# A change to a kernel

A Trainium2 kernel in raw Bass. Each change is traced through the code before it is run; then its result is given, and at the end why.

## The inputs

From the reference program:

~~~python
D_MODEL = 1024
BATCH = 1
SEQ = 512
DEPTH = 2
N_A_LAYERS = DEPTH // 2
N_B_LAYERS = DEPTH - N_A_LAYERS
EPS = 1e-6
CHUNK = 128
A_WIDTH = 2 * D_MODEL
A_GROUP_WIDTH = 256
A_GROUPS = A_WIDTH // A_GROUP_WIDTH
HEAD_DIM = 128
DILATED_GROUPS = ((128, 1), (512, 4), (2048, 16))
N_GROUPS = len(DILATED_GROUPS)
Q_HEADS_PER_GROUP = D_MODEL // HEAD_DIM
KV_HEADS_PER_GROUP = 2
Q_PER_KV = Q_HEADS_PER_GROUP // KV_HEADS_PER_GROUP
N_Q_HEADS = N_GROUPS * Q_HEADS_PER_GROUP
N_KV_HEADS = N_GROUPS * KV_HEADS_PER_GROUP
B_WIDTH = Q_HEADS_PER_GROUP * HEAD_DIM
BAND = 128
DEPTH_2 = 1
CHUNK_2 = 64
LEFT_CHUNKS = 8
BAND_2 = (LEFT_CHUNKS + 1) * CHUNK_2
N_HEADS = 8
HEAD_DIM_2 = 64
D_ATTN = N_HEADS * HEAD_DIM_2
REL_CLIP = 128
D_CONV = 512
CONV_WIDTH = 31
N_BRANCH = 2
D_IN = 3 * D_ATTN + 2 * D_CONV + N_BRANCH * D_MODEL
D_FF = 2816
_drawn_inputs = setup_inputs
def setup_inputs(seed=0):
    out = dict(first_inputs(seed))
    for name, value in second_inputs(seed + 1).items():
        if name != "x":
            out[name + "_2"] = value
    return out
def setup_inputs(seed=0):
    import zlib
    import numpy as np
    out = dict(_drawn_inputs(seed))
    spreads = {}
    factors = {'a_ada_b': 7.431,
     'a_norm_g': 3.946,
     'a_sgu_g': 8.0,
     'a_b_spatial': 8.0,
     'kv_ada_b': 8.0,
     'kv_norm_g': 8.0,
     'k_norm_g': 8.0,
     'b_ada_b': 8.0,
     'b_norm_g': 8.0,
     'b_q_norm_g': 8.0,
     'conv_glu_bias_2': 200.0,
     'conv_ln_b_2': 200.0,
     'ffn2_norm_post_2': 29.016,
     'ffn1_norm_pre_2': 8.0,
     'ffn1_w_gate_2': 3.333,
     'ffn1_w_up_2': 3.123,
     'ffn1_w_down_2': 3.135,
     'ffn1_norm_post_2': 8.0,
     'mix_norm_pre_2': 8.0,
     'gate_bias_2': 8.0,
     'rel_table_2': 8.0,
     'w_attn_out_2': 3.715,
     'conv_dw_b_2': 64.0,
     'conv_ln_g_2': 64.0,
     'mix_norm_post_2': 29.482,
     'ffn2_norm_pre_2': 8.0}
    for name, (base, spread) in spreads.items():
        noise = np.random.default_rng([zlib.crc32(name.encode()), seed]).standard_normal(out[name].shape)
        drawn = base * np.exp(spread * noise) if base else spread * noise
        out[name] = __import__('jax').numpy.asarray(drawn.astype(out[name].dtype))
    for name, factor in factors.items():
        out[name] = (out[name] * factor).astype(out[name].dtype)
    return out
~~~

## The kernel

This version passes the check below. Parts that the changes do not touch are left out, as marked.

~~~python
from contextlib import ExitStack
import numpy as np
import concourse.bass as bass
from concourse import mybir
ALU = mybir.AluOpType
ACT = mybir.ActivationFunctionType
AX = mybir.AxisListType.X
F32 = mybir.dt.float32
F32R = mybir.dt.float32r
P = 128
D = 1024
KD = D // P
T = 512
TT = T // P
EPS = 1e-6
AW = 2048
AG = 8
AN = AW // P
NQ = 8
# ... lines 20 to 28 left out
CT = 4
REL = 257
SLOT = 16 * P
MASKED = -1e30
PHASES = [("v", 8, 16), ("uz", 16, 32), ("ao", 8, 8), ("kv", 6, 12), ("qz", 16, 32), ("bo", 4, 8),
# ... lines 34 to 36 left out
C0, T0 = {}, {}
_c = _t = 0
for _name, _nc, _nt in PHASES:
    C0[_name], T0[_name] = _c, _t
    _c, _t = _c + _nc, _t + _nt
TILES_END = {name: T0[name] + nt for name, _, nt in PHASES}
# ... lines 43 to 53 left out
class Chain:
    def __init__(self, eng, sem):
        self.eng, self.sem, self.base, self.n, self.i, self.per = eng, sem, 0, 0, None, 0
    def done(self, ins):
        ins.then_inc(self.sem, 1)
        self.n += 1
        at = self.base + self.n
        self.eng.wait_ge(self.sem, at if self.i is None else self.i * self.per + at)
    def enter(self, i, per):
        self.base, self.n, self.i, self.per = self.base + self.n, 0, i, per
    def leave(self, count):
        assert self.n == self.per, (self.n, self.per)
        self.base, self.n, self.i = self.base + count * self.per, 0, None
DIST_AT, DIST_W = (0, 256, 768), (256, T, T)
# ... lines 68 to 76 left out
def build(nc, x, c, a_ada_w, a_ada_b, a_norm_g, a_w_in, a_sgu_g, a_w_spatial, a_b_spatial, a_w_out,
# ... lines 78 to 92 left out
    with ctx:
        KB = 1024
# ... lines 95 to 103 left out
        w_high = at("w_high", W0 + 16 * KB, 2 * SLOT, F32R)
        w_low = at("w_low", W0 + 32 * KB, 2 * SLOT, F32R)
        xT = at("xT", X0, KD * T)
        h_high = at("h_high", HH, KD * T, F32R)
        h_low = at("h_low", HL, KD * T, F32R)
# ... lines 109 to 149 left out
        yb = at("yb", BH, KD * T)
# ... lines 151 to 180 left out
        acc = [bank("acc0"), bank("acc1")]
# ... lines 182 to 186 left out
        out_bank = [[acc[0], acc[1], sc[0], sc[1]], [sc[2], tr[0], misc, ob]]
# ... lines 188 to 191 left out
        tile_ready = sem("tile_ready")
        evac = [sem("evac0"), sem("evac1")]
# ... lines 194 to 208 left out
        h32_ready, h_high_ready, h_ready = sem("h32_ready"), sem("h_high_ready"), sem("h_ready")
# ... lines 210 to 220 left out
        pv_ready, o_taken = sem("pv_ready"), sem("o_taken")
# ... lines 222 to 254 left out
        def wide(k, t):
            return k * 2 * P + t * P
# ... lines 257 to 262 left out
        def _(sp):
# ... lines 264 to 269 left out
            def put(s, off, w, k0, nk, n0, n):
                dst = raw[:, s * SLOT + off:s * SLOT + off + nk * n].rearrange("p (k n) -> p k n", k=nk)
                src = w[:, k0:k0 + nk, n0:n0 + n] if isinstance(n0, int) else w[:, k0:k0 + nk, bass.ds(n0, n)]
# ... lines 273 to 283 left out
            def chunk_tall(q, s, w, k0, nk, n0):
# ... lines 285 to 287 left out
                put(s, 0, w, k0, half, n0, P)
                put(s, half * P, w, k0 + half, half, n0, P)
# ... lines 290 to 334 left out
            q0 = C0["qz"] // 2
# ... lines 336 to 338 left out
            q0 = C0["bo"] // 2
# ... lines 340 to 342 left out
            def ffn(l):
                for part, k0, nk in (("a", 0, FFA), ("b", FFA, FFB)):
                    q0 = C0[f"gu{l}{part}"] // 2
                    with sp.Fori(0, nk // 2) as i:
                        for s in range(2):
                            n0 = i * 256 + (k0 + s) * P
                            chunk_paired(i + q0, s, W[f"g{l}"], n0, W[f"u{l}"], n0)
                    q0 = C0[f"dn{l}{part}"] // 2
                    with sp.Fori(0, 4) as i:
                        for s in range(2):
                            chunk_tall(i + q0, s, W[f"d{l}"], k0, nk, i * 256 + s * P)
# ... lines 354 to 392 left out
        def _(pool):
# ... lines 394 to 396 left out
            pool.affine_select(out=ident[:, :], in_=ident[:, :], compare_op=ALU.not_equal, fill=1.0, base=0,
# ... lines 398 to 408 left out
            pool.affine_select(out=wsp[:, :].rearrange("t (g s) -> t g s", g=AG),
                               in_=wsp[:, :].rearrange("t (g s) -> t g s", g=AG), compare_op=ALU.is_ge, fill=0.0,
                               base=0, pattern=[[0, AG], [-1, P]], channel_multiplier=1).then_inc(wsp_ready, 1)
            load_block(2)
            for g in range(GROUPS):
                for h in range(NQ):
                    n = g * NQ + h
                    own.done(pool.memset(slopes[:, n:n + 1], float(np.exp2(np.float32(-8.0 * (n + 1) / (GROUPS * NQ))))))
            pool.wait_ge(h_ready, KD)
# ... lines 418 to 424 left out
            for g in range(GROUPS):
                off, w = DIST_AT[g], DIST_W[g]
                part = dist[:, off:off + w]
                if g == 0:
                    pool.wait_ge(h_ready, 3 * KD)
                    own.done(pool.iota(part, pattern=[[1, w]], base=P - w, channel_multiplier=-1,
                                       allow_small_or_imprecise_dtypes=True))
                    own.done(pool.affine_select(out=part, in_=part, compare_op=ALU.is_ge, fill=MASKED, base=0,
                                                pattern=[[1, w]], channel_multiplier=-1))
                else:
                    pool.iota(bias[:, off:off + w].bitcast(mybir.dt.int32), pattern=[[-1, w]], base=w - P,
                              channel_multiplier=1).then_inc(dist_int, 1)
            for g in range(GROUPS):
# ... lines 438 to 441 left out
                pool.affine_select(out=part, in_=part, compare_op=ALU.is_ge, fill=MASKED, base=w - P,
                                   pattern=[[-1, w]], channel_multiplier=1).then_inc(dist_ready, 1)
        @block.tensor
        def _(pe):
            def product(b, tq, s, where, t, high, low, k0, nk, ready=None, base=0, between=None):
                if not isinstance(tq, int) or tq > 0:
                    pe.wait_ge(evac[b], tq)
                for k in range(nk):
                    if ready is not None:
                        pe.wait_ge(ready, base + k + 1)
                    o = s * SLOT + where(k, t)
                    hi = high[:, (k0 + k) * T:(k0 + k + 1) * T]
                    lo = low[:, (k0 + k) * T:(k0 + k + 1) * T]
                    grouped = between is not None
                    pe.matmul(acc[b][:, :], w_high[:, o:o + P], hi, start=(k == 0), stop=False, skip_group_check=grouped)
                    pe.matmul(acc[b][:, :], w_high[:, o:o + P], lo, start=False, stop=False, skip_group_check=grouped)
                    mm = pe.matmul(acc[b][:, :], w_low[:, o:o + P], hi, start=False, stop=(k == nk - 1),
                                   skip_group_check=grouped)
                    if k == nk - 1:
                        mm.then_inc(tile_ready, 1)
                    if between is not None:
                        between(k)
            def chunk(c):
                pe.wait_ge(w_ready, c + 1)
# ... lines 466 to 478 left out
            def ada_sum(table, b):
                pe.wait_ge(ada_used, b * KD + KD)
                for n in range(KD):
                    o = ob[:, KD * b + n:KD * b + n + 1] if isinstance(b, int) else ob[:, bass.ds(b * KD + n, 1)]
                    mm = pe.matmul(o, table[:, n * P:(n + 1) * P], ones[:, 0:1], start=True, stop=True)
                mm.then_inc(ada_read, 1)
# ... lines 485 to 488 left out
            for k in range(KD):
                if k >= 3:
                    pe.wait_ge(x_stored, k - 2)
                for t in range(TT):
                    mm = pe.transpose(xb[k % 3][:, t * P:(t + 1) * P], xin[:, t * D + k * P:t * D + (k + 1) * P], ident[:, :])
                mm.then_inc(x_turned, 1)
# ... lines 495 to 500 left out
            for j, n in enumerate(ROW_COUNTS):
                mm = pe.transpose(sc[0][:, j * P:j * P + n], rows[j][0:n, :], ident[0:n, 0:n])
            mm.then_inc(rows_turned, 1)
# ... lines 504 to 507 left out
            for g in range(AG):
                mm = pe.transpose(sc[1 + g // 4][:, g % 4 * P:(g % 4 + 1) * P], wsp[:, g * P:(g + 1) * P], ident[:, :])
            mm.then_inc(wsp_turned, 1)
            def v_turn(n, j, tq):
# ... lines 512 to 516 left out
                for t in range(TT):
                    mm = pe.transpose(sc[1 + j][:, t * P:(t + 1) * P], v_gel[j][:, t * P:(t + 1) * P], ident[:, :])
                mm.then_inc(v_turned, 1)
            def v_pair(i, first, ready=None):
                for s in range(2):
                    chunk(2 * i + s)
                    for t in range(2):
                        product(t, 2 * i + s, s, wide, t, h_high, h_low, 0, KD,
                                *((h_ready, 0) if first and s == t == 0 else ()))
# ... lines 526 to 532 left out
            q0, t0 = C0["uz"], T0["uz"] // 2
            with pe.Fori(0, 4) as i:
                for m in range(4):
                    j = m % 2
                    chunk(4 * i + (q0 + m))
                    product(0, 4 * i + (t0 + m), j, paired, 0, h_high, h_low, 0, KD)
# ... lines 539 to 543 left out
                    for t in range(TT):
                        mm = pe.matmul(sc[1 + j][:, t * P:(t + 1) * P], vs[j][:, t * P:(t + 1) * P], ws[:, :],
                                       start=True, stop=True)
                    mm.then_inc(mix_ready, 1)
                    product(1, 4 * i + (t0 + m), j, paired, 1, h_high, h_low, 0, KD)
                ada_sum(ada2_acc, i + 3)
            q0, t0 = C0["ao"], T0["ao"] // 2
            for s in range(2):
                chunk(q0 + s)
                product(s, t0, s, tall, 0, b_high, b_low, 0, AN, *((y_ready, 0) if s == 0 else ()))
            with pe.Fori(1, 4) as i:
                for s in range(2):
                    chunk(2 * i + (q0 + s))
# ... lines 557 to 559 left out
            def kv_after(m):
                if m < 3:
                    pe.wait_ge(evac[1], T0["kv"] // 2 + m + 1)
# ... lines 563 to 569 left out
                else:
                    for j in range(2):
                        n = 2 * (m - 3) + j
                        pe.wait_ge(evac[j], T0["kv"] // 2 + m + 1)
                        if n >= 2:
                            pe.wait_ge(v1_stored, n - 1)
                        for t in range(TT):
                            mm = pe.transpose(sc[1 + j][:, t * P:(t + 1) * P], v_raw[j][:, t * P:(t + 1) * P], ident[:, :])
                        mm.then_inc(v1_turned, 1)
            for m in range(6):
                chunk(C0["kv"] + m)
                product(0, T0["kv"] // 2 + m, m % 2, wide, 0, b_high, b_low, 0, KD,
                        *((h_ready, KD) if m == 0 else ()))
                if m > 0:
                    kv_after(m - 1)
                product(1, T0["kv"] // 2 + m, m % 2, wide, 1, b_high, b_low, 0, KD)
            kv_after(5)
            TQ = T0["qz"] // 2
            def q_half(s, n, h):
                b = n % 2
                if n % 2 == h == 0:
                    chunk(2 * s + (C0["qz"] + n // 2))
                if h == 0:
                    pe.wait_ge(evac[b], 2 * s + (TQ + n // 2))
                for k in range(4 * h, 4 * h + 4):
                    if s == n == 0:
                        pe.wait_ge(h_ready, 2 * KD + k + 1)
                    o = n // 2 * SLOT + paired(k, b)
                    hi, lo = h_high[:, k * T:(k + 1) * T], h_low[:, k * T:(k + 1) * T]
                    pe.matmul(acc[b][:, :], w_high[:, o:o + P], hi, start=(k == 0), stop=False, skip_group_check=True)
                    pe.matmul(acc[b][:, :], w_high[:, o:o + P], lo, start=False, stop=False, skip_group_check=True)
                    mm = pe.matmul(acc[b][:, :], w_low[:, o:o + P], hi, start=False, stop=(k == KD - 1),
                                   skip_group_check=True)
                if h == 1:
                    mm.then_inc(tile_ready, 1)
            def scores(a, j, kv, r):
# ... lines 606 to 610 left out
                for g in range(GROUPS):
                    w = (min(2, qt + 1) if g == 0 else qt + 1) * P
                    k = (g * NKV + kv) * T
                    mm = pe.matmul(sc[g][:, DIST_W[g] - w:DIST_W[g]], qT[j][g][:, qt * P:(qt + 1) * P],
                                   kT[:, k + (qt + 1) * P - w:k + (qt + 1) * P], start=True, stop=True)
                mm.then_inc(scores_ready, 1)
            def turn(a, r):
                qt = TT - 1 - r
                pe.wait_ge(p_scaled, 4 * a + (r + 1))
                at_ = 0
                for g in range(GROUPS):
                    e = 3 * r + g
                    if not isinstance(a, int) or 6 * a + e // 2 > 0:
                        pe.wait_ge(p_stored[e % 2], 6 * a + e // 2)
                    for m in range(min(2, qt + 1) if g == 0 else qt + 1):
                        mm = pe.transpose(tr[e % 2][:, m * P:(m + 1) * P], s_row[r % 2][:, at_:at_ + P], ident[:, :])
                        at_ += P
                    mm.then_inc(p_turned, 1)
            def square_sums(s):
                if not isinstance(s, int) or s > 1:
                    pe.wait_ge(o_taken, s - 1)
                pe.wait_ge(evac[0], 2 * s + (TQ + 2))
                for g in range(GROUPS):
                    for t in range(TT):
                        mm = pe.matmul(ob[:, 480 + g * TT + t:481 + g * TT + t], q_sq[g][:, t * P:(t + 1) * P],
                                       ones[:, 0:1], start=True, stop=True)
                mm.then_inc(qsq_summed, 1)
            def weighted(a, kv, last=False):
                for b in range(2):
                    pe.wait_ge(p_stored[b], 6 * a + 6)
                if last:
                    pe.wait_ge(o_taken, a)
                else:
                    pe.wait_ge(qms_ready, a + 2)
                order = [(1, k) for k in range(TT)] + [(2, k) for k in range(TT)] + [(0, k) for k in range(TT)]
                for n, (g, k) in enumerate(order):
                    end = min(k + 2, TT) if g == 0 else TT
                    src = k * 256 if g == 0 else D + (g - 1) * 4 * T + k * T + k * P
                    v = k * KVH * P + (g * NKV + kv) * P
                    mm = pe.matmul(ob[:, k * P:end * P], v1[:, v:v + P], pT[:, src:src + (end - k) * P],
                                   start=(n == 0), stop=(n == len(order) - 1), skip_group_check=True)
                mm.then_inc(pv_ready, 1)
# ... lines 653 to 658 stand in the diff
                        q_half(s, n, 0)
                        if n == 3:
                            square_sums(s)
                    if s > 1 and n == 1:
                        weighted(s - 2, (s - 2) // 4)
                    if s > 0:
# ... lines 665 to 679 stand in the diff
                                *((ready, base) if ready is not None and s == t == 0 else ()))
                for s in range(2):
# ... lines 682 to 688 stand in the diff
                    for s in range(2):
                        chunk(q0 + s)
                        for t in range(2):
                            first = part == "a" and s == t == 0
                            if first and l == 2:
                                pe.wait_ge(ms_ready, 6)
                            product(t, t0 + s, s, paired, t, h_high, h_low, 0, KD,
                                    *((h_ready, hb) if first else ()),
                                    between=(lambda k: sum_square(6, k)) if first and l == 2 else None)
                            if first and l == 1:
                                sums(2)
                    with pe.Fori(1, nk // 2) as i:
                        for s in range(2):
                            chunk(2 * i + (q0 + s))
                            for t in range(2):
                                product(t, 2 * i + (t0 + s), s, paired, t, h_high, h_low, 0, KD)
                    q0, t0 = C0[f"dn{l}{part}"], T0[f"dn{l}{part}"] // 2
                    for s in range(2):
                        chunk(q0 + s)
                        product(s, t0, s, tall, 0, b_high, b_low, 0, nk,
                                *((hid_ready, (l - 1) * (FFA + FFB) + (0 if part == "a" else FFA)) if s == 0 else ()))
                    with pe.Fori(1, 4) as i:
                        for s in range(2):
                            chunk(2 * i + (q0 + s))
                            product(s, i + t0, s, tall, 0, b_high, b_low, 0, nk)
                sums(nb)
                if l == 1:
                    sums(nb + 1)
            ffn(1, 4 * KD, 3)
            q0, t0 = C0["mix"], T0["mix"] // 2
            for m in range(4):
                chunk(q0 + m)
                for t in range(2):
                    product(t, t0 + m, m % 2, paired, t, h_high, h_low, 0, KD,
                            *((h_ready, 5 * KD) if m == t == 0 else ()))
            def v2_turn(n):
# ... lines 725 to 727 left out
                for t in range(TT):
                    mm = pe.transpose(sc[1 + n % 2][:, t * P:(t + 1) * P], v2_raw[n % 2][:, t * P:(t + 1) * P], ident[:, :])
                mm.then_inc(v2_turned, 1)
            for m in range(6):
                chunk(q0 + 4 + m)
                for t in range(2):
                    product(t, t0 + 4 + m, m % 2, wide, t, h_high, h_low, 0, KD)
# ... lines 735 to 747 left out
            def turn2(n):
# ... lines 749 to 752 left out
                for k in range(qt + 1):
                    mm = pe.transpose(tr[n % 2][:, k * P:(k + 1) * P], s2_row[n % 2][:, k * P:(k + 1) * P], ident[:, :])
                mm.then_inc(p2_turned, 1)
            def weighted2(h):
# ... lines 757 to 761 left out
                for k in range(TT):
                    mm = pe.matmul(bank2[r0:r0 + HD2, k * P:T], v2[:, k * T + h * HD2:k * T + (h + 1) * HD2],
                                   p2T[:, k * T + k * P:(k + 1) * T], start=(k == 0), stop=(k == TT - 1),
                                   skip_group_check=True)
                mm.then_inc(pv2_ready, 1)
# ... lines 767 to 769 left out
            q0, t0 = C0["gates"], T0["gates"] // 2
            def gate_half(n):
                p = n // 2
                m, b = p // 2, p % 2
                if n % 4 == 0:
                    chunk(q0 + m)
                if n % 2 == 0:
                    pe.wait_ge(evac[b], t0 + m)
                for k in range(n % 2 * 4, n % 2 * 4 + 4):
                    o = m % 2 * SLOT + paired(k, b)
                    hi, lo = h_high[:, k * T:(k + 1) * T], h_low[:, k * T:(k + 1) * T]
                    pe.matmul(acc[b][:, :], w_high[:, o:o + P], hi, start=(k == 0), stop=False, skip_group_check=True)
                    pe.matmul(acc[b][:, :], w_high[:, o:o + P], lo, start=False, stop=False, skip_group_check=True)
                    mm = pe.matmul(acc[b][:, :], w_low[:, o:o + P], hi, start=False, stop=(k == KD - 1),
                                   skip_group_check=True)
                if n % 2 == 1:
                    mm.then_inc(tile_ready, 1)
# ... lines 787 to 797 left out
            for n in range(CT):
                mm = pe.matmul(misc[:, :], ones[:, :], cy[:, n * T:(n + 1) * T], start=(n == 0), stop=(n == CT - 1))
            mm.then_inc(ln_sum, 1)
# ... lines 801 to 804 left out
            q0, t0 = C0["outs"], T0["outs"] // 2
            pe.wait_ge(o2_ready, H2 // 2)
            for m in range(4):
                chunk(q0 + m)
# ... lines 809 to 812 left out
            out_wide("wo", h_high, h_low, 0, m_ready, 0)
            sums(5)
            ffn(2, 6 * KD, 7)
            for k in range(KD):
                pe.wait_ge(x_updated, 2 * KD + k + 1)
                for t in range(TT):
                    mm = pe.transpose(out_bank[k // 4][t][:, k % 4 * P:(k % 4 + 1) * P],
                                      xT[:, k * T + t * P:k * T + (t + 1) * P], ident[:, :])
                    if k % 4 == 3:
                        mm.then_inc(out_turned, 1)
        @block.scalar
        def _(act):
            def high_part(q, s, tiles):
                act.wait_ge(w_landed[s], 32 * q + 32)
                if not isinstance(tiles, int) or tiles > 0:
                    act.wait_ge(tile_ready, tiles)
                act.activation(w_high[:, s * SLOT:(s + 1) * SLOT], raw[:, s * SLOT:(s + 1) * SLOT], ACT.Copy)\
# ... lines 830 to 842 left out
            def high_of(src, dst, k, ready, at_least, done):
                act.wait_ge(ready, at_least)
                act.activation(seg(dst, k * T, T), src, ACT.Copy).then_inc(done, 1)
# ... lines 846 to 858 left out
            for k in range(KD):
                high_of(n2[k % 2][:, :], h_high, k, h32_ready, k + 1, h_high_ready)
            def v_pair(i, first):
                for s in range(2):
                    next_high(i, s, 4 * i + 2 * s)
                    for t in range(2):
                        act.wait_ge(tile_ready, 4 * i + (2 * s + t + 1))
                        if not (first and s == 0):
                            act.wait_ge(v_turned, 4 * i + (2 * s + t - 1))
                        act.activation(v_gel[t][:, :], acc[t][:, :], ACT.Gelu_apprx_tanh).then_inc(evac[t], 1)
# ... lines 869 to 880 left out
            q0, t0 = C0["uz"] // 2, T0["uz"]
            with act.Fori(0, 8) as i:
                for j in range(2):
                    next_high(i + q0, j, 4 * i + (t0 + 2 * j))
                    act.wait_ge(tile_ready, 4 * i + (t0 + 2 * j + 1))
                    act.activation(ug[j][:, :], acc[0][:, :], ACT.Gelu_apprx_tanh).then_inc(evac[0], 1)
                    act.wait_ge(tile_ready, 4 * i + (t0 + 2 * j + 2))
                    act.activation(zs[j][:, :], acc[1][:, :], ACT.Silu).then_inc(evac[1], 1)
                    high_of(y32[j][:, :], b_high, 2 * i + j, y32_ready, 2 * i + (j + 1), y_high_ready)
            q0, t0 = C0["ao"] // 2, T0["ao"]
# ... lines 891 to 896 left out
            act.wait_ge(tile_ready, TILES_END["ao"])
            for k in range(KD):
                high_of(n2[k % 2][:, :], b_high, k, h32_ready, KD + k + 1, h_high_ready)
            for m in range(6):
                next_high(C0["kv"] // 2 + m // 2, m % 2, T0["kv"] + 2 * m)
# ... lines 902 to 905 left out
                for t in range(2):
                    act.wait_ge(tile_ready, T0["kv"] + 2 * m + t + 1)
                    if m < 3:
                        if m > 0:
                            act.wait_ge(k_done, 2 * (m - 1) + t + 1)
                        act.activation(k_raw[t][:, :], acc[t][:, :], ACT.Copy)
                        act.activation(k_sq[t][:, :], acc[t][:, :], ACT.Square).then_inc(evac[t], 1)
                    else:
# ... lines 914 to 916 left out
                        act.activation(v_raw[t][:, :], acc[t][:, :], ACT.Copy).then_inc(evac[t], 1)
                if m < 4:
                    for k in (2 * m, 2 * m + 1):
                        high_of(n2[k % 2][:, :], h_high, k, h32_ready, 2 * KD + k + 1, h_high_ready)
            q0, t0 = C0["qz"] // 2, T0["qz"]
            def head_bias(a):
                if not isinstance(a, int) or a > 0:
                    act.wait_ge(scores_taken, 4 * a)
                for g in range(GROUPS):
                    part = slice(DIST_AT[g], DIST_AT[g] + DIST_W[g])
                    ins = act.activation(bias[:, part], dist[:, part], ACT.Identity, scale=seg(slopes, a + g * NQ, 1))
                ins.then_inc(bias_ready, 1)
            def store_g0(a, r):
                qt = TT - 1 - r
                n = min(2, qt + 1)
                act.wait_ge(p_turned, 12 * a + (3 * r + 1))
                if a > 0:
                    act.wait_ge(pv_ready, a)
                o = (qt - 1) * 256 + P if qt > 0 else 0
                act.activation(pT[:, o:o + n * P], tr[3 * r % 2][:, 0:n * P], ACT.Copy).then_inc(p_stored[3 * r % 2], 1)
            def store_g2(a, r):
                qt = TT - 1 - r
                e = 3 * r + 2
                act.wait_ge(p_turned, 12 * a + (e + 1))
                if not isinstance(a, int) or a > 0:
                    act.wait_ge(pv_ready, a)
                dst = pT[:, D + 4 * T:D + 8 * T].rearrange("p (k i) -> p k i", i=T)[:, 0:qt + 1, qt * P:(qt + 1) * P]
                act.activation(dst, tr[e % 2][:, 0:(qt + 1) * P].rearrange("p (k i) -> p k i", i=P), ACT.Copy)\
                   .then_inc(p_stored[e % 2], 1)
            def leave(s, n):
                j = s % 2
                act.wait_ge(tile_ready, 4 * s + (t0 + n + 1))
                if n == 0 and s > 0:
                    act.wait_ge(scores_ready, 4 * s - 4)
                    act.wait_ge(qsq_summed, s)
                if n < 3:
                    act.activation(qT[j][n][:, :], acc[n % 2][:, :], ACT.Copy)
                    act.activation(q_sq[n][:, :], acc[n % 2][:, :], ACT.Square).then_inc(evac[n % 2], 1)
                else:
# ... lines 956 to 961 stand in the diff
                        act.wait_ge(qms_ready, s + 1)
                        act.activation(tiny[:, Q_RT:Q_RT + 12], tiny[:, Q_MS:Q_MS + 12], ACT.Sqrt).then_inc(q_root, 1)
                    if s > 0 and n > 0:
                        store_g0(s - 1, n - 1)
                    elif s > 1:
                        store_g0(s - 2, 3)
                    if s > 0:
                        w = (min(2, TT - n) + 2 * (TT - n)) * P
                        act.wait_ge(top_ready, 4 * (s - 1) + (n + 1))
                        act.activation(s_row[n % 2][:, 0:w], s_row[n % 2][:, 0:w], ACT.Exp,
                                       bias=tiny[:, NM + n % 2:NM + n % 2 + 1],
                                       accum_out=tiny[:, LS + n % 2:LS + n % 2 + 1]).then_inc(p_ready, 1)
                    if s < NQ:
                        leave(s, n)
                    if s > 0 and n > 0:
                        store_g2(s - 1, n - 1)
                    elif s > 1:
# ... lines 979 to 992 stand in the diff
                for t in range(2):
                    n = 2 * m + t
                    act.wait_ge(evac[t], t0 // 2 + m + 1)
                    square(xT[:, n * T:(n + 1) * T], t, 2, n)
            def apply(base, hbase):
                for k in range(KD):
                    high_of(n2[k % 2][:, :], h_high, k, h32_ready, base + k + 1, h_high_ready)
            def squares_of_x(n, base):
                for k in range(KD):
                    act.wait_ge(x_updated, base + k + 1)
                    square(xT[:, k * T:(k + 1) * T], k % 2, n, k)
            def highs_of_x(gain, group, wait, n=None):
                for k in range(KD):
                    x_k = xT[:, k * T:(k + 1) * T]
                    wait(k)
                    act.activation(h_high[:, k * T:(k + 1) * T], x_k, ACT.Copy, scale=col(gain, k)).then_inc(h_high_ready, 1)
                    if n is not None:
                        square(x_k, k % 2, n, k)
            def ffn(l, nb, n_in):
                h0 = (l - 1) * (FFA + FFB)
                for part, nk in (("a", FFA), ("b", FFB)):
                    q0, t0 = C0[f"gu{l}{part}"] // 2, T0[f"gu{l}{part}"]
                    hb = h0 + (FFA if part == "b" else 0)
                    def hidden(i, first=False):
                        for s in range(2):
                            next_high(i + q0, s, 4 * i + (t0 + 2 * s))
                            if first and s == 0:
                                root(n_in)
                            act.wait_ge(evac[0], 2 * i + (t0 // 2 + s + 1))
                            act.activation(sg[s][:, :], sg[s][:, :], ACT.Silu).then_inc(silu_ready, 1)
                            high_of(hd[s][:, :], b_high, 2 * i + s, hid32_ready, 2 * i + (hb + s + 1), hid_high_ready)
                    if part == "a":
                        hidden(0, first=True)
                    with act.Fori(1 if part == "a" else 0, nk // 2) as i:
                        hidden(i)
                    q0, t0 = C0[f"dn{l}{part}"] // 2, T0[f"dn{l}{part}"]
                    if part == "a":
                        with act.Fori(0, 4) as i:
                            for s in range(2):
                                next_high(i + q0, s, 2 * i + (t0 + s))
                                act.wait_ge(tile_ready, 2 * i + (t0 + s + 1))
                                act.activation(seg(f, (2 * i + s) * T, T), acc[s][:, :], ACT.Copy).then_inc(evac[s], 1)
# ... lines 1035 to 1044 left out
            highs_of_x("ffn1_norm_pre_2", 4, lambda k: act.wait_ge(tile_ready, TILES_END["bo"]))
# ... lines 1046 to 1049 left out
            q0, t0 = C0["mix"] // 2, T0["mix"]
            for m in range(4):
                next_high(q0 + m // 2, m % 2, t0 + 2 * m)
                act.wait_ge(tile_ready, t0 + 2 * m + 2)
                if m >= 2:
                    act.wait_ge(evac[0], t0 // 2 + m - 1)
                act.activation(c_sig[m % 2][:, :], acc[1][:, :], ACT.Sigmoid, bias=col("conv_glu_bias_2", 4 + m))\
                   .then_inc(evac[1], 1)
            for m in range(6):
                next_high(q0 + 2 + m // 2, m % 2, t0 + 8 + 2 * m)
                for t in range(2):
                    act.wait_ge(tile_ready, t0 + 8 + 2 * m + t + 1)
# ... lines 1062 to 1068 left out
                    act.activation(dst, acc[t][:, :], ACT.Copy).then_inc(evac[t], 1)
# ... lines 1070 to 1080 left out
            q0, t0 = C0["gates"] // 2, T0["gates"]
            def gate(p):
                act.wait_ge(tile_ready, t0 + p + 1)
                if p == 7:
                    act.wait_ge(conv_step, CONV * CT)
                act.activation(gates[p % 2][:, p // 2 * T:(p // 2 + 1) * T], acc[p % 2][:, :], ACT.Identity,
# ... lines 1087 to 1111 left out
            for n in range(CT):
# ... lines 1113 to 1115 left out
                high_of(cy_n, b_high, 4 + n, conv_silu, n + 1, conv_high)
            for b in range(2):
                act.wait_ge(evac[b], T0["gates"] // 2 + KD)
                act.activation(gates[b][:, :], gates[b][:, :], ACT.Sigmoid).then_inc(gates_ready, 1)
            q0, t0 = C0["outs"] // 2, T0["outs"]
            with act.Fori(0, 2) as i:
                for s in range(2):
                    next_high(i + q0, s, 8 * i + (t0 + 4 * s))
                    for j in range(2):
                        n = 4 * i + (2 * s + j)
                        high_of(m32[:, :], h_high, n, m32_ready, n + 1, m_high)
            q0, t0 = C0["wo"] // 2, T0["wo"]
            for m in range(4):
                next_high(q0 + m // 2, m % 2, t0 + 2 * m)
                for t in range(2):
                    n = 2 * m + t
                    act.wait_ge(tile_ready, t0 + n + 1)
                    square(acc[t][:, :], t, 5, n)
                    act.activation(f[:, n * T:(n + 1) * T], acc[t][:, :], ACT.Copy).then_inc(evac[t], 1)
# ... lines 1135 to 1142 left out
        def _(dve):
            own = Chain(dve, dve_own)
            def low_part(q, s):
                dve.wait_ge(w_high_ready, 2 * q + (s + 1))
                w = slice(s * SLOT, (s + 1) * SLOT)
                dve.tensor_tensor(w_low[:, w], raw[:, w], w_high[:, w].bitcast(F32), ALU.subtract).then_inc(w_ready, 1)
# ... lines 1149 to 1153 left out
            def low_of(src, high, low, k, ready, at_least, done):
                dve.wait_ge(ready, at_least)
                dve.tensor_tensor(seg(low, k * T, T), src, seg(high, k * T, T).bitcast(F32), ALU.subtract)\
                   .then_inc(done, 1)
# ... lines 1158 to 1176 left out
            def apply(hbase, scale, shift, high, low, tiles=range(KD)):
                for k in tiles:
                    if k >= 2:
                        dve.wait_ge(h_high_ready, hbase + k - 1)
                        dve.wait_ge(h_ready, hbase + k - 1)
# ... lines 1182 to 1189 left out
                    if k > tiles[0]:
                        low_of(n2[(k - 1) % 2][:, :], high, low, k - 1, h_high_ready, hbase + k, h_ready)
                k = tiles[-1]
                low_of(n2[k % 2][:, :], high, low, k, h_high_ready, hbase + k + 1, h_ready)
            def ada_block(table, bufs, b, k0, nk, sums_taken=None):
                for k in range(k0, k0 + nk):
# ... lines 1196 to 1235 left out
            apply(0, lambda k: derived_col(A_A + k), lambda k: ada_col(SHIFT_A + k), h_high, h_low)
# ... lines 1237 to 1266 left out
            q0, t0 = C0["uz"] // 2, T0["uz"] // 2
# ... lines 1268 to 1275 left out
            with dve.Fori(0, 4) as i:
                own.enter(i, 4)
                for m in range(4):
# ... lines 1279 to 1301 left out
                    low_of(y32[j][:, :], b_high, b_low, n, y_high_ready, n + 1, y_ready)
# ... lines 1303 to 1305 left out
            def residual(tq, s, m, gate):
                dve.wait_ge(tile_ready, tq)
                x_m = seg(xT, m * T, T)
                dve.scalar_tensor_tensor(out=x_m, in0=acc[s][:, :], scalar=seg(ada, m + gate, 1), in1=x_m,
# ... lines 1310 to 1314 left out
            q0, t0 = C0["ao"] // 2, T0["ao"]
# ... lines 1316 to 1327 left out
            dve.wait_ge(tile_ready, TILES_END["ao"])
# ... lines 1329 to 1349 left out
            for m in range(6):
# ... lines 1351 to 1353 left out
                if m < 4:
                    apply(2 * KD, lambda k: derived_col(A_B + k), lambda k: ada_col(SHIFT_B + k), h_high, h_low,
# ... lines 1356 to 1366 left out
            q0, t0 = C0["qz"] // 2, T0["qz"]
# ... lines 1368 to 1370 left out
                dve.wait_ge(p_turned, 12 * a + (e + 1))
                if a > 0:
                    dve.wait_ge(pv_ready, a)
                dst = pT[:, D:D + 4 * T].rearrange("p (k i) -> p k i", i=T)[:, 0:qt + 1, qt * P:(qt + 1) * P]
                dve.tensor_copy(dst, tr[e % 2][:, 0:(qt + 1) * P].rearrange("p (k i) -> p k i", i=P))\
                   .then_inc(p_stored[e % 2], 1)
            def tops(a, j, r):
                qt = TT - 1 - r
                b = r % 2
                dve.wait_ge(scores_ready, 4 * a + (r + 1))
                if 4 * a + r >= 2:
                    dve.wait_ge(p_turned, 3 * (4 * a + r - 1))
                if r == 0:
                    dve.wait_ge(bias_ready, a + 1)
                at_ = 0
                for g in range(GROUPS):
                    w = (min(2, qt + 1) if g == 0 else qt + 1) * P
                    d0 = DIST_AT[g] + DIST_W[g] - w
                    qr = Q_R + 12 * j + g * TT + qt
                    ins = dve.scalar_tensor_tensor(out=s_row[b][:, at_:at_ + w], in0=sc[g][:, DIST_W[g] - w:DIST_W[g]],
                                                   scalar=tiny[:, qr:qr + 1], in1=bias[:, d0:d0 + w],
                                                   op0=ALU.mult, op1=ALU.add)
                    at_ += w
                ins.then_inc(scores_taken, 1)
                dve.wait_ge(scores_taken, 4 * a + (r + 1))
                own.done(dve.tensor_reduce(tiny[:, MX + b:MX + b + 1], s_row[b][:, 0:at_], AX, ALU.max))
                dve.tensor_scalar(tiny[:, NM + b:NM + b + 1], tiny[:, MX + b:MX + b + 1], -1.0, None, ALU.mult)\
                   .then_inc(top_ready, 1)
            def scale(a, r):
                b = r % 2
                at_ = (min(2, TT - r) + 2 * (TT - r)) * P
                dve.wait_ge(p_ready, 4 * a + (r + 1))
                own.done(dve.reciprocal(tiny[:, LI + b:LI + b + 1], tiny[:, LS + b:LS + b + 1]))
                dve.tensor_scalar(s_row[b][:, 0:at_], s_row[b][:, 0:at_], tiny[:, LI + b:LI + b + 1], None, ALU.mult)\
                   .then_inc(p_scaled, 1)
# ... lines 1406 to 1411 stand in the diff
                    if before[0] >= 0:
                        scale(*before)
                    if s < NQ and n == 3:
                        dve.wait_ge(qsq_summed, s + 1)
                        dve.tensor_scalar(tiny[:, Q_MS:Q_MS + 12], ob[:, 480:492], 1.0 / P, EPS, ALU.mult, ALU.add)\
                           .then_inc(qms_ready, 1)
                    if s > 1 and n == 1:
# ... lines 1419 to 1424 stand in the diff
                        dve.wait_ge(q_root, s + 1)
                        dve.reciprocal(tiny[:, Q_R + 12 * (s % 2):Q_R + 12 * (s % 2) + 12], tiny[:, Q_RT:Q_RT + 12])\
                           .then_inc(qr_ready, 1)
                    if s < NQ and n % 2 == 0:
                        next_low(s + q0, n // 2)
# ... lines 1430 to 1437 stand in the diff
            for m in range(4):
                next_low(q0 + m // 2, m % 2)
                for t in range(2):
                    residual(t0 + 2 * m + t + 1, t, 2 * m + t, GATE_B)
                    add_square(2, 2 * m + t, t)
            def low_of_x(gain, group, k):
                dve.wait_ge(h_high_ready, group * KD + k + 1)
                dve.scalar_tensor_tensor(out=h_low[:, k * T:(k + 1) * T], in0=xT[:, k * T:(k + 1) * T], scalar=col(gain, k),
                                         in1=h_high[:, k * T:(k + 1) * T].bitcast(F32), op0=ALU.mult, op1=ALU.subtract)\
                   .then_inc(h_ready, 1)
            def ffn(l, nb, n_in):
                h0 = (l - 1) * (FFA + FFB)
                for part, nk in (("a", FFA), ("b", FFB)):
                    q0, t0 = C0[f"gu{l}{part}"] // 2, T0[f"gu{l}{part}"]
                    hb = h0 + (FFA if part == "b" else 0)
                    def hidden(i, first=False):
                        for s in range(2):
                            n = 2 * i + s
                            if first and s == 0:
                                mean_square(n_in)
                                next_low(i + q0, s)
                                rstd_of(n_in)
                            else:
                                next_low(i + q0, s)
                            dve.wait_ge(tile_ready, 2 * n + (t0 + 1))
                            dve.tensor_tensor(sg[s][:, :], rstd[:, :], acc[0][:, :], ALU.mult).then_inc(evac[0], 1)
                            dve.wait_ge(tile_ready, 2 * n + (t0 + 2))
                            dve.tensor_tensor(hd[s][:, :], rstd[:, :], acc[1][:, :], ALU.mult).then_inc(evac[1], 1)
                            dve.wait_ge(evac[1], n + (t0 // 2 + 1))
                            dve.wait_ge(silu_ready, n + (hb + 1))
                            dve.tensor_tensor(hd[s][:, :], sg[s][:, :], hd[s][:, :], ALU.mult).then_inc(hid32_ready, 1)
                            low_of(hd[s][:, :], b_high, b_low, n, hid_high_ready, n + (hb + 1), hid_ready)
                    if part == "a":
                        hidden(0, first=True)
                    with dve.Fori(1 if part == "a" else 0, nk // 2) as i:
                        hidden(i)
                    q0, t0 = C0[f"dn{l}{part}"] // 2, T0[f"dn{l}{part}"]
# ... lines 1475 to 1479 left out
                def down(i, last=False):
                    for s in range(2):
                        if not (last and s == 1):
                            next_low(i + q0, s)
                        dve.wait_ge(tile_ready, 2 * i + (t0 + s + 1))
                        f_m = seg(f, (2 * i + s) * T, T)
                        dve.tensor_tensor(f_m, f_m, acc[s][:, :], ALU.add).then_inc(evac[s], 1)
# ... lines 1487 to 1491 left out
            def add_normed(gain, base, n=None, low=None):
                for k in range(KD):
# ... lines 1494 to 1497 left out
                    if low is not None and k > 0:
                        low(k - 1)
                dve.wait_ge(x_updated, base + KD)
                if low is not None:
                    low(KD - 1)
# ... lines 1503 to 1508 left out
            apply(5 * KD, lambda k: col("mix_norm_pre_2", k), None, h_high, h_low)
            q0, t0 = C0["mix"] // 2, T0["mix"]
            dve.wait_ge(h_ready, 6 * KD)
            dve.memset(glu[:, :].rearrange("p (n t) -> p n t", t=GW)[:, :, 0:PAD], 0.0).then_inc(toep_free, 1)
            dve.wait_ge(toep_free, 1)
            for m in range(4):
                next_low(q0 + m // 2, m % 2)
                dve.wait_ge(evac[1], t0 // 2 + m + 1)
                dve.scalar_tensor_tensor(out=glu[:, m * GW + PAD:(m + 1) * GW], in0=acc[0][:, :],
# ... lines 1518 to 1596 left out
            for n in range(CT):
                low_of(cy[:, n * T:(n + 1) * T], b_high, b_low, 4 + n, conv_high, n + 1, conv_ready)
            q0, t0 = C0["outs"] // 2, T0["outs"]
            dve.wait_ge(gates_ready, 2)
            with dve.Fori(0, 2) as i:
                for s in range(2):
                    next_low(i + q0, s)
                    for j in range(2):
                        n = 4 * i + (2 * s + j)
                        for t in range(2):
                            dve.wait_ge(tile_ready, 2 * n + (t0 + 1 + t))
                            dve.tensor_tensor(branch[t][:, :], seg(gates[t], n * T, T), acc[t][:, :], ALU.mult)\
# ... lines 1609 to 1612 left out
                        low_of(m32[:, :], h_high, h_low, n, m_high, n + 1, m_ready)
# ... lines 1614 to 1620 left out
            for t in range(2):
                dve.wait_ge(evac[t], T0["wo"] // 2 + 4)
            add_normed(lambda k: col("mix_norm_post_2", k), KD, low=lambda k: low_of_x("ffn2_norm_pre_2", 6, k))
# ... lines 1624 to 1648 left out
~~~

## The check

Each version is built for the chip and then run in the instruction-level simulator with its race detector on. The run must end, and the outputs must be finite and agree with the reference within bounds. A version can fail by a data race, a semaphore race, a deadlock, NaN or inf, wrong values, a read of memory that it has not written, or a refusal by the build. The simulator fills memory that was never written with NaN and refuses most reads of bytes that still belong to an earlier tile.

## Change 1, to the kernel above

~~~diff
--- before.py
+++ after.py
@@ -653,6 +653,20 @@
             pe.wait_ge(v1_stored, KVH)
             pe.wait_ge(k_done, KVH)
             pe.wait_ge(ada_cols, 4)
+            def out_part(t, k0, k1):
+                if k0 == 0:
+                    chunk(C0["bo"])
+                    pe.wait_ge(evac[t], T0["bo"] // 2)
+                for k in range(k0, k1):
+                    pe.wait_ge(h_ready, 3 * KD + k + 1)
+                    o = wide(k, t)
+                    hi, lo = h_high[:, k * T:(k + 1) * T], h_low[:, k * T:(k + 1) * T]
+                    pe.matmul(acc[t][:, :], w_high[:, o:o + P], hi, start=(k == 0), stop=False, skip_group_check=True)
+                    pe.matmul(acc[t][:, :], w_high[:, o:o + P], lo, start=False, stop=False, skip_group_check=True)
+                    mm = pe.matmul(acc[t][:, :], w_low[:, o:o + P], hi, start=False, stop=(k == KD - 1),
+                                   skip_group_check=True)
+                if k1 == KD:
+                    mm.then_inc(tile_ready, 1)
             for s in range(NQ + 1):
                 for n in range(4):
                     if s < NQ:
@@ -665,15 +679,21 @@
                         scores(s - 1, (s - 1) % 2, (s - 1) // 4, n)
                     if s < NQ:
                         q_half(s, n, 1)
+                    elif n > 0:
+                        out_part(*((0, 0, 4), (0, 4, 6), (1, 0, 6))[n - 1])
                     if s > 0 and n > 0:
                         turn(s - 1, n - 1)
                     elif s > 1:
                         turn(s - 2, 3)
+            for t in range(2):
+                out_part(t, 6, 7)
             turn(NQ - 1, 3)
             weighted(NQ - 1, 1, last=True)
-            def out_wide(name, high, low, k0, ready=None, base=0):
+            for t in range(2):
+                out_part(t, 7, 8)
+            def out_wide(name, high, low, k0, ready=None, base=0, s0=0):
                 q0, t0 = C0[name], T0[name] // 2
-                for s in range(2):
+                for s in range(s0, 2):
                     chunk(q0 + s)
                     for t in range(2):
                         product(t, t0 + s, s, wide, t, high, low, k0, KD,
@@ -682,7 +702,7 @@
                     chunk(q0 + 2 + s)
                     for t in range(2):
                         product(t, t0 + 2 + s, s, wide, t, high, low, k0, KD)
-            out_wide("bo", h_high, h_low, 0, h_ready, 3 * KD)
+            out_wide("bo", h_high, h_low, 0, s0=1)
             def ffn(l, hb, nb):
                 for part, nk in (("a", FFA), ("b", FFB)):
                     q0, t0 = C0[f"gu{l}{part}"], T0[f"gu{l}{part}"] // 2
@@ -956,6 +976,8 @@
                     if s > 1:
                         act.wait_ge(o_taken, s - 1)
                     act.activation(zb[j][:, :], acc[1][:, :], ACT.Silu).then_inc(evac[1], 1)
+            def yb_high(k):
+                high_of(yb[:, k * T:(k + 1) * T], h_high, k, o_taken, k + 1, h_high_ready)
             for s in range(NQ + 1):
                 for n in range(4):
                     if s < NQ and n == 3:
@@ -979,14 +1001,18 @@
                         store_g2(s - 2, 3)
                     if s < NQ and n % 2 == 0:
                         next_high(s + q0, n // 2, 4 * s + (t0 + n))
+                    if s == NQ:
+                        if n == 0:
+                            act.wait_ge(tile_ready, TILES_END["qz"])
+                        for k in ((0, 1, 2), (3, 4, 5), (6,), ())[n]:
+                            yb_high(k)
                 if s < NQ:
                     if s == 0:
                         act.wait_ge(dist_ready, GROUPS)
                     head_bias(s)
             store_g0(NQ - 1, 3)
             store_g2(NQ - 1, 3)
-            for k in range(KD):
-                high_of(yb[:, k * T:(k + 1) * T], h_high, k, o_taken, k + 1, h_high_ready)
+            yb_high(NQ - 1)
             q0, t0 = C0["bo"] // 2, T0["bo"]
             for m in range(4):
                 next_high(q0 + m // 2, m % 2, t0 + 2 * m)
@@ -1406,6 +1432,8 @@
             def output(a):
                 dve.wait_ge(pv_ready, a + 1)
                 dve.tensor_tensor(yb[:, a * T:(a + 1) * T], ob[:, :], zb[a % 2][:, :], ALU.mult).then_inc(o_taken, 1)
+            def yb_low(k):
+                low_of(yb[:, k * T:(k + 1) * T], h_high, h_low, k, h_high_ready, 3 * KD + k + 1, h_ready)
             for s in range(NQ + 1):
                 for n in range(4):
                     before = (s - 1, n - 1) if n > 0 else (s - 2, 3)
@@ -1419,6 +1447,9 @@
                         output(s - 2)
                     if s > 0:
                         tops(s - 1, (s - 1) % 2, n)
+                    if s == NQ:
+                        for k in ((0, 1), (2, 3, 4), (5, 6), ())[n]:
+                            yb_low(k)
                     if before[0] >= 0:
                         store_g1(*before)
                     if s < NQ and n == 3:
@@ -1430,8 +1461,7 @@
             scale(NQ - 1, 3)
             store_g1(NQ - 1, 3)
             output(NQ - 1)
-            for k in range(KD):
-                low_of(yb[:, k * T:(k + 1) * T], h_high, h_low, k, h_high_ready, 3 * KD + k + 1, h_ready)
+            yb_low(NQ - 1)
             q0, t0 = C0["bo"] // 2, T0["bo"]
             dve.wait_ge(ada_cols, 4)
             clear_sum()
~~~

### Trace

1. Hunks in diff order.
 - PE, new `out_part(t, k0, k1)`: matmuls into `acc[t]` from `w_high`/`w_low` at `wide(k, t)` (slot 0) and `h_high`/`h_low` tile k. Waits on `w_ready`, `evac[t]` and `h_ready`; increments `tile_ready` once per t.
 - PE loop: trip s = 8 gets `out_part` calls at n = 1, 2, 3 with (0,0,4), (0,4,6), (1,0,6). After the loop come (t,6,7) for both t, then `turn(7, 3)`, `weighted(7)`, then (t,7,8).
 - PE `out_wide`: new parameter `s0`; "bo" is called with `s0=1` and without the ready wait.
 - ACT, new `yb_high(k)`: reads `yb`, writes `h_high`, waits on `o_taken`, increments `h_high_ready`.
 - ACT loop at s = 8: waits for `tile_ready` 100, then k lists (0,1,2), (3,4,5), (6), (); k = 7 follows the loop.
 - DVE, new `yb_low(k)`: writes `h_low`, waits on `h_high_ready`, increments `h_ready`.
 - DVE loop at s = 8: k lists (0,1), (2,3,4), (5,6), (), placed between `tops` and `store_g1`; k = 7 follows the loop.

2. Constants. From the printed `PHASES`, C0 is v 0, uz 8, ao 24, kv 32, qz 38, bo 54. T0 is v 0, uz 16, ao 48, kv 56, qz 68, bo 100. `TILES_END["qz"]` = 100 and `T0["bo"] // 2` = 50.

3. Are the weights of chunk 54 ready during s = 8? `chunk(54)` waits for `w_ready` 55. The bodies of `next_high`/`next_low` are left out. The tile argument of `next_high` (`4 * i + 2 * s` for chunk 2i+s) is the count at which chunk 2i+s−1 has finished, so they prepare the following chunk in the other slot. At s = 7, n = 2, `next_low(26, 1)` follows chunk 53 and so prepares chunk 54 in slot 0. ACT's argument there is 28+68+2 = 98, when chunk 52 has finished with slot 0. The wait is met, and o = `wide(k, t)` with no slot offset reads the right slot.

4. Are the accumulators free? `evac[0]` and `evac[1]` reach 34 before qz, plus 2 per s over 8 trips, which is 50. `evac[t] >= 50` therefore waits for the last q and z reads in `leave(7, 2)` and `leave(7, 3)`. Scores use `sc`, turns use `tr` and weighted uses `ob`, so the open groups in `acc` share no bank with them.

5. Is `h_high` overwritten while q matmuls still read it? ACT first executes `act.wait_ge(tile_ready, TILES_END["qz"])`. That count of 100 is set by the last q_half matmul at s = 7, n = 3, and the Trainium skill says MATMULs complete in program order. `h_low` is written only after `h_high_ready`, which follows the same wait. No overwrite occurs.

6. Semaphore bases. `h_high_ready` and `h_ready` stand at 24 after the three `apply` rounds, the 3·KD base that DVE's removed loop also used. Tile k of yb therefore brings each of them to 25+k.

7. Trip s = 8, n = 0.
 - PE: `scores(7, .., 0)`, no out_part, `turn(6, 3)`. That turn waits for `p_scaled` 28 and brings `p_turned` to 12·6+12 = 84.
 - DVE: `scale(6, 3)` sets `p_scaled` 28; then `tops(7, 1, 0)`; then `yb_low(0)` and `yb_low(1)`, waiting for `h_high_ready` 25 and 26; then `store_g1(6, 3)`.
 - ACT: `store_g0(6, 3)`; Exp on `top_ready` 29; `store_g2(6, 3)` on `p_turned` 84; then `yb_high` 0, 1, 2.
 Is there a cycle already? Turn e = 11 needs `p_stored[1]` 41, which is store_g0 of e = 9 on ACT, ahead of the Exp. It does not need store_g1. `o_taken` 3 is long met. ACT thus reaches `h_high_ready` 27, DVE reaches `h_ready` 26, and the trip drains.

8. Trip s = 8, n = 1, in PE program order: `weighted(6)`, `scores(7, .., 1)`, `out_part(0, 0, 4)`, `turn(7, 0)`. `weighted(6)` needs both `p_stored` at 42, met by the n = 0 stores, and `qms_ready` 8, met at s = 7, n = 3. `scores` has its waits in left-out lines and is unmoved. `out_part(0, 0, 4)` then runs k = 0, 1, 2, 3 with `pe.wait_ge(h_ready, 3 * KD + k + 1)`, so 25, 26, 27, 28.

9. Who supplies `h_ready` 28? It is `yb_low(3)`, in DVE's n = 1 list (2, 3, 4). DVE gets there: `scale(7, 0)` needs `p_ready` 29 (ACT's n = 0 Exp), `output(6)` needs `pv_ready` 7 (PE has issued weighted(6)), and `tops(7, 1, 1)` needs `scores_ready` 30 and `p_turned` 84. `yb_low(2)` finds `h_high_ready` 27 and sets `h_ready` 27. `yb_low(3)` then waits for `h_high_ready` 28.

10. Who supplies `h_high_ready` 28? It is `yb_high(3)`, in ACT's list for n = 1. In that trip ACT first runs `store_g0(7, 0)`, whose wait is `act.wait_ge(p_turned, 12 * a + (3 * r + 1))` = 85, then the Exp, `store_g2(7, 0)`, and only then the yb list.

11. Who supplies `p_turned` 85? The transposes of `turn` add one per g, and 84 is the total through head 6. The 85th is the first group of `turn(7, 0)`. In PE's program that call stands after `out_part(0, 0, 4)`, which is held at k = 3 for `h_ready` 28.

12. Can any engine slip past? PE waits for DVE's `yb_low(3)`, DVE waits for ACT's `yb_high(3)`, ACT waits for PE's `turn(7, 0)`, and PE cannot reach it before finishing out_part. Each engine runs its own stream in program order past a wait, and no other instruction raises these semaphores here. Counts 27, 27 and 84 stay where they are. The ring closes on every schedule.

13. Could an off-by-one in the lists undo this? ACT's n = 0 entry is (0, 1, 2), so three highs precede `store_g0(7, 0)`, while `range(0, 4)` needs four. One tile is missing, exactly k = 3.

14. Remaining places, briefly. `out_part(0, 4, 6)` at n = 2 needs k = 5, which is high at ACT n = 1 and low at DVE n = 2, while ACT n = 2 waits for turn(7, 1), behind that out_part. Those are highs issued before the dependent wait, so that trip alone would be sound. `out_part(1, 0, 6)` reuses the same tiles. `out_wide` with `s0=1` leaves no ready wait, but its chunk 55 follows every tile in PE order.

15. Weighing. Addresses, banks and counts agree with the old sequence; the fault is the order of waits at s = 8, n = 1. The forecast is a hang that is certain and met before any output is written.

Verdict before the run: it deadlocks (chance of passing: 3 in 100).

### Result

The version deadlocked.

~~~text
DeadlockException: Deadlock detected!
simulate(): machine quiescent with 13 timeline(s) still parked — deadlock:
  Core 0: DVE waits for ACT, ACT waits for PE, PE waits for DVE.
  The program has branches, so an instruction said to be still to come may never run.
  Core 0: DVE is stuck at I-10850 (TensorTensor, kernel.py:1182): h_high_ready (Sem144) is 27 and must be >= 28. ACT I-8331 (Activation, kernel.py:865) would add 1, but comes 5 instructions after I-8323, where ACT is stuck; 28 more instructions would add to it.
  Core 0: ACT is stuck at I-8323 (EventSemaphore, just before kernel.py:956): p_turned (Sem172) is 84 and must be >= 85. PE I-3972 (Matmult, kernel.py:626) would add 1, but comes 5 instructions after I-3966, where PE is stuck; 11 more instructions would add to it.
  Core 0: PE is stuck at I-3966 (Matmult, kernel.py:664): h_ready (Sem145) is 27 and must be >= 28. DVE I-10850 (TensorTensor, kernel.py:1182) would add 1, but DVE is stuck at it; 28 more instructions would add to it.
~~~

## Trying a fix

Step 13 of the trace names the fault: ACT's n = 0 list stops at tile 2. The message shows it: DVE lacks `h_high_ready` 28, PE lacks `h_ready` 28, ACT lacks `p_turned` 85. Tile 3's high must precede `store_g0(7, 0)`; moving it keeps PE's early matmuls.

~~~diff
--- before.py
+++ after.py
@@ -1005,5 +1005,5 @@
                         if n == 0:
                             act.wait_ge(tile_ready, TILES_END["qz"])
-                        for k in ((0, 1, 2), (3, 4, 5), (6,), ())[n]:
+                        for k in ((0, 1, 2, 3), (4, 5), (6,), ())[n]:
                             yb_high(k)
                 if s < NQ:
~~~

ACT now reaches `h_high_ready` 28 in n = 0; `o_taken` 4 is long met. DVE's `yb_low(3)` frees `out_part(0, 0, 4)`, so `turn(7, 0)` gives 85. `yb_low(4)` waits for ACT's n = 1 list, but `scale(7, 0)` and `tops(7, 1, 1)` precede it. At n = 2, highs 4 and 5 are already issued. Every final count stays the same. The remaining risk is a left-out wait or a shared address that the hang hid. Chance of passing: 88 in 100.

The patched version passed the check.

The run confirms that with `yb_high(3)` in ACT's n = 0 list the program ends and passes; it was not run on a chip. The patch cures the fault: it moves one high ahead of ACT's waits on `turn(7, 0)` and changes no wait and no count. It keeps all the early `out_part` calls and DVE's lists as the change wrote them. The run bears out the forecast for `yb_low(4)`, and no second fault showed. No other printed list needs mending.

## Why change 1 failed

The rule comes from the code and the message: each engine stops at an unmet wait, so three waits in a ring never end. Before the change, the highs and lows of `yb` and the "bo" product all stood after the loop and after the last turn and stores, so no turn waited behind them.

A chip would hang too: the Trainium skill's page on hangs names an unsatisfiable set of semaphore waits as a usual cause.

The trace in hindsight. Steps 8 to 12 decided the case and hold, and step 13 named the missing tile, which the patched version moves. Step 3 rested on the left-out bodies of `next_high` and `next_low`, and step 8 on the left-out head of `scores`; the stop on `h_ready` inside `out_part` shows that `chunk(54)` and the evac wait were met. Step 14's view that the n = 2 trip is sound agrees with the pass of the patched version, which leaves that trip's lists as they were.

To carry over. When work is interleaved into a pipelined loop over several in-order engines, check for each trip that every tile the consumer awaits is produced before the producer's own wait on something the consumer issues later. Compare the per-trip tile lists of all engines against the consumer's ranges.
